# A change to a kernel

A Trainium2 kernel in raw Bass. Each change is traced through the code before it is run; then its result is given, and at the end why.

## The inputs

From the reference program:

~~~python
D_MODEL = 1024
BATCH = 1
SEQ = 256
DEPTH = 2
DEC_BATCH = 8
DEC_SEQ = 1
PAST_LEN = 1024
PAGE_SIZE = 128
N_A_LAYERS = DEPTH // 2
N_B_LAYERS = DEPTH - N_A_LAYERS
D_PLE = 256
D_FF = 2816
EPS = 1e-6
SSM_EXPAND = 2
D_INNER = SSM_EXPAND * D_MODEL
SSM_HEAD_DIM = 64
SSM_HEADS = D_INNER // SSM_HEAD_DIM
SSM_GROUPS = 8
HEADS_PER_GROUP = SSM_HEADS // SSM_GROUPS
D_STATE = 128
CONV_W = 4
CONV_DIM = D_INNER + 2 * SSM_GROUPS * D_STATE
SSD_CHUNK = 128
ATT_HEAD_DIM = 64
ATT_HEADS = D_MODEL // ATT_HEAD_DIM
ATT_KV_HEADS = 4
ATT_GROUP = ATT_HEADS // ATT_KV_HEADS
WINDOW = 128
Q_BLOCK = 128
ROPE_THETA = 10000.0
kernel_name = "yoco_mamba2_swa_sink_macaron_decoder_step"
F32 = jnp.float32
~~~

The reference program's inputs, by name, type and shape:

~~~text
x_prompt: float32 [1, 256, 1024]
x_sample: float32 [8, 1, 1024]
state_ssm: float32 [1, 8, 32, 64, 128]
state_conv: float32 [1, 8, 3, 4096]
cache_k: float32 [8, 128, 4, 64]
cache_v: float32 [8, 128, 4, 64]
p_prompt: float32 [2, 1, 256, 256]
p_sample: float32 [2, 8, 1, 256]
ffn1_norm: float32 [2, 1024]
ffn1_wi: float32 [2, 1024, 5632]
ffn1_wo: float32 [2, 2816, 1024]
mix_norm: float32 [2, 1024]
ffn2_norm: float32 [2, 1024]
ffn2_wi: float32 [2, 1024, 5632]
ffn2_wo: float32 [2, 2816, 1024]
ple_norm: float32 [2, 1024]
ple_gate: float32 [2, 1024, 1024]
ple_proj: float32 [2, 256, 1024]
ssm_in: float32 [1, 1024, 6176]
ssm_conv_w: float32 [1, 4, 4096]
ssm_conv_b: float32 [1, 4096]
ssm_dt_bias: float32 [1, 32]
ssm_a_log: float32 [1, 32]
ssm_d: float32 [1, 32]
ssm_norm: float32 [1, 2048]
ssm_out: float32 [1, 2048, 1024]
kv_norm: float32 [1024]
w_kv: float32 [1024, 512]
k_norm: float32 [64]
w_q: float32 [1, 1024, 1024]
q_norm: float32 [1, 64]
attn_sinks: float32 [1, 16]
w_o: float32 [1, 1024, 1024]
~~~

## The kernel

This version passes the check below. Parts that the changes do not touch are left out, as marked.

~~~python
from contextlib import ExitStack
import numpy as np
import concourse.bass as bass
from concourse import mybir
F32 = mybir.dt.float32
F32R = mybir.dt.float32r
ACT = mybir.ActivationFunctionType
ALU = mybir.AluOpType
AX = mybir.AxisListType
P = 128
D = 1024
KT = D // P
# ... lines 13 to 16 left out
EPS = 1e-6
# ... lines 18 to 31 left out
U0 = {}
for _name, _n in STAGES:
    U0[_name] = sum(n for _, n in STAGES[:len(U0)])
A0, _a = {}, 0
for _name, _n in STAGES:
    A0[_name] = _a
    if not (_name[:3] in ("f1o", "f2o") or _name in ("sout", "o")):
        _a += 4 * _n if _name[:2] == "pp" else _n
A0["end"] = _a
BSTAGE = {"f1o0": 0, "sout": 1, "f2o0": 2, "f1o1": 3, "o": 4, "f2o1": 5}
NORM = {"f1i0": 0, "sin": 1, "f2i0": 2, "pg0": 3, "f1i1": 4, "q": 5, "f2i1": 6, "pg1": 7}
POOLED = ["sin", "f2i0", "pg0", "f1i1", "q", "f2i1", "pg1"]
XREADY = {"f1i0": 0, "sin": 8, "f2i0": 16, "pg0": 24, "f1i1": 32, "q": 40, "f2i1": 48, "pg1": 56}
HREADY = {"f1o0": 0, "sout": FT, "f2o0": FT + XT, "f1o1": 2 * FT + XT, "o": 3 * FT + XT, "f2o1": 3 * FT + XT + 8}
C_ID, C_TRI, C_ONE, C_BLK, C_ROT, C_COS, C_SIN, C_MASK = 0, 128, 256, 384, 512, 640, 640 + N, 640 + 2 * N
C_IND, C_SEL = C_MASK + 384, C_MASK + 388
C_EPS = C_SEL + G
C_WIN = C_EPS + 1
C_EPQ = C_WIN + 38
C_SGN = C_EPQ + 1
NC_ = C_SGN + 1
G_F1, G_MIX, G_F2, G_PLE, G_KV = 0, 16, 32, 48, 64
V_CW, V_CB, V_D, V_NG, V_ALOG, V_DTB, V_KN, V_QN, V_SINKD, V_SINK = 72, 200, 232, 248, 264, 265, 266, 267, 268, 269
V_QS = 269 + AH
NV = V_QS + 1
DT_STEPS = 10
ATANH = (0.14006083166778943, 0.14000885871391391, 0.20010764547514603, 0.33333208128558084)
Z_FIRST = [0, 1, 2]
Z_AFTER = {0: [3, 4], 1: [5], 2: [6], 3: [7], 4: [8], 5: [9], 6: [10], 7: [11, 12, 13, 14, 15]}
SIN = [("dt", 0)] + [("z", _t) for _t in Z_FIRST]
for _g in range(G):
    SIN += [("conv", 4 * _g + _k) for _k in range(4)] + [("z", _t) for _t in Z_AFTER[_g]]
CONV_TILE = [t_ for _g in range(G) for t_ in (16 + _g, 24 + _g, 2 * _g, 2 * _g + 1)]
LAST_CONV = [SIN.index(("conv", 4 * _g + 3)) for _g in range(G)]
PRE_AT = 7
CHUNK_AT = [14, 17, 21, 25, 30, 35, 41, 46]
DEC_CONV_AT = [e_ + 1 for e_ in LAST_CONV]
DEC_SILU_AT = [e_ + 2 for e_ in LAST_CONV]
DEC_PROD_AT = [14] + [e_ + 3 for e_ in LAST_CONV[1:]]
DEC_AT = [16, 19, 23, 27, 32, 37, 43, 46]
GATE_AT = [19, 22, 26, 30, 36, 46, 48, 50]
NORM_AT = [t_ + 1 for t_ in GATE_AT]
SUMS_AT = [t_ + (g_ in (1, 3, 4)) for g_, t_ in enumerate(NORM_AT)]
ROOT_AT = [SUMS_AT[3], NORM_AT[7]]
APPLY_AT = 43
SLOTS = ROOT_AT[1] + 1
SPREAD_AT = [7, 8]
H0_BUF = [0, 1, 2, 0, 1, 2, 1, 1]
H0_FIRST = {9: 1, 13: 2}
H0_NEXT = {0: 3, 1: 4, 2: 5, 4: 6, 6: 7}
def sin_bank(j):
    return j if j < 4 else j + 1 if j < 7 else (j + 1) % 2
def h0_turn(g):
    return H0_BUF[:g + 1].count(H0_BUF[g])
def late_unit(n):
    if n < 17:
        return U0["f2i0"] + 10 + 2 * n
    if n < 40:
        return U0["pp0"] + n - 17
    return U0["f1i1"] + 4 + 5 * (n - 40) // 3
PAIRS = 8
Q_ROUNDS = [U0["q"] // RING, (U0["q"] + 6 + PAIRS) // RING + 1]
# ... lines 94 to 100 stand in the diff
    return base + j + 4 * i, (base + j) // RING + i, (base + j) % RING
def trunk_kernel(nc, weights, xT, g1, pT, cst, vec, convst, ssm0, kcT, vc_in, ck, cv,
                 y_out, ssm_p, conv_t, kv_p, ssm_s, conv_h, k_old, v_old, kv_new):
    dtx_rows = nc.dram_tensor("dtx_rows", (G, SEQS * 256), F32, kind="Internal").ap()
    stat_rows = nc.dram_tensor("stat_rows", (G, N), F32, kind="Internal").ap()
    with ExitStack() as ctx:
        def sb(name, shape, dt=F32):
            return ctx.enter_context(nc.sbuf_tensor(name, shape, dt))
        def sem(name):
            return ctx.enter_context(nc.semaphore(name))
        raw = sb("raw", [P, RING, UNIT])
        whi = sb("whi", [P, RING, UNIT], F32R)
        wlo = sb("wlo", [P, RING, UNIT], F32R)
        x = sb("x", [P, KT, N])
        xh = sb("xh", [P, KT, N], F32R)
        xl = sb("xl", [P, KT, N], F32R)
        sq = sb("sq", [P, KT * N])
        with nc.sbuf_tensor("under", [P, 2 * FT * N], F32) as under:
            h0buf = [under[:, o:o + 2048] for o in (0, 8 * N, 22 * N)]
            xraw = under[:, 16 * N:16 * N + 4 * 268].rearrange("p (k n) -> p k n", k=4)
            cbb = [under[:, 16 * N + 1072 + 256 * b:16 * N + 1328 + 256 * b] for b in range(2)]
            ones0, eps0, gain0 = under[:, 43 * N:43 * N + P], under[:, 43 * N + P:43 * N + P + 1], under[:, 43 * N + 132:43 * N + 132 + KT]
            isc = under[:, 40 * N:40 * N + 256]
            crow = under[:, 40 * N + 256:40 * N + 512]
            c_pad = [under[:, 40 * N + 512 + 258 * b:40 * N + 770 + 258 * b] for b in range(2)]
            late_b5 = under[:, 36 * N:36 * N + 2048]
            probs = [under[:, 8 * N + 768 * b:8 * N + 768 * b + 768].rearrange("p (b n) -> p b n", b=2) for b in range(2)]
            spread_q = under[:, 30 * N:35 * N]
            q_swap, sin_q = [under[:, (41 + b) * N:(42 + b) * N] for b in range(2)], under[:, 43 * N:44 * N]
            probs_t = [under[:, 8 * N + 1536 + 768 * b:8 * N + 2304 + 768 * b].rearrange("p (b n) -> p b n", b=2) for b in range(2)]
        hh = sb("hh", [P, FT, N], F32R)
        hl = sb("hl", [P, FT, N], F32R)
        xact = sb("xact", [P, CT, N])
        with nc.sbuf_tensor("xh2", [P, KT, N], F32R) as xh2, nc.sbuf_tensor("xl2", [P, KT, N], F32R) as xl2:
            pass
        zs = sb("zs", [P, XT, N])
        ph = sb("ph", [P, 2, N], F32R)
        pl = sb("pl", [P, 2, N], F32R)
        gu = sb("gu", [P, 4, N])
        rstd = sb("rstd", [P, N])
        cs = sb("cs", [P, NC_])
        vs = sb("vs", [P, NV])
        avec = sb("avec", [P, 1])
        gsq = sb("gsq", [P, 2, N])
        small = sb("small", [P, 1024])
        bank = [ctx.enter_context(nc.psum_tensor(f"bank{b}", [P, 512], F32)) for b in range(4)]
        scores_ = ctx.enter_context(nc.psum_tensor("bank45", [P, 2, 512], F32))
        bank += [scores_[:, 0, :], scores_[:, 1, :]]
        turned = ctx.enter_context(nc.psum_tensor("bank67", [P, 2, 512], F32))
        bank += [turned[:, 0, :], turned[:, 1, :]]
        ident, tri, ones = cs[:, C_ID:C_ID + P], cs[:, C_TRI:C_TRI + P], cs[:, C_ONE:C_ONE + P]
        eps = cs[:, C_EPS:C_EPS + 1]
        blk, rot = cs[:, C_BLK:C_BLK + P], cs[:, C_ROT:C_ROT + P]
        cosT, sinT, mask = cs[:, C_COS:C_COS + N], cs[:, C_SIN:C_SIN + N], cs[:, C_MASK:C_MASK + 384]
        sq3 = sq[:, :].rearrange("p (k n) -> p k n", k=KT)
        raw_landed = [sem(f"raw_landed{s}") for s in range(RING)]
        hi_ready = sem("hi_ready")
        lo_ready = sem("lo_ready")
        unit_used = sem("unit_used")
        a_free = sem("a_free")
        b_done = sem("b_done")
        b_free = sem("b_free")
        xh_ready = sem("xh_ready")
        xl_ready = sem("xl_ready")
        sq_ready = sem("sq_ready")
        sq_pair = sem("sq_pair")
        sums_done = sem("sums_done")
        std_ready = sem("std_ready")
        silu_done = sem("silu_done")
        h_ready = sem("h_ready")
        hh_ready = sem("hh_ready")
        hl_ready = sem("hl_ready")
        w_init = sem("w_init")
        gain_landed = sem("gain_landed")
        x_pair = [sem(f"x_pair{h}") for h in range(4)]
        half_landed = [sem(f"half_landed{s}") for s in range(2)]
# ... lines 177 to 183 stand in the diff
        ph_ready = sem("ph_ready")
        pl_ready = sem("pl_ready")
        pj_done = sem("pj_done")
        sig_done = sem("sig_done")
        dve_step = sem("dve_step")
        pool_step = sem("pool_step")
        stored = sem("stored")
        x_final = sem("x_final")
        conv_first = sem("conv_first")
        conv_sum = sem("conv_sum")
        conv_act = sem("conv_act")
        dt_d_step = sem("dt_d_step")
        dt_a_step = sem("dt_a_step")
        dec_sum = sem("dec_sum")
        dec_act = sem("dec_act")
        dec_pad = sem("dec_pad")
        pre_p = sem("pre_p")
        pre_d = sem("pre_d")
        pre_a = sem("pre_a")
        pre_const = sem("pre_const")
        hist_ready = sem("hist_ready")
        tail_copied = sem("tail_copied")
        dec_prod = sem("dec_prod")
        dec_copied = sem("dec_copied")
        dec_sel = sem("dec_sel")
        dec_read = sem("dec_read")
        dec_y = sem("dec_y")
        dtx_tr = sem("dtx_tr")
        dtx_row = sem("dtx_row")
        dtx_out = sem("dtx_out")
        h0_landed = [sem(f"h0_landed{b}") for b in range(3)]
        h0_used = sem("h0_used")
        ssd_in = sem("ssd_in")
        ssd_diff = sem("ssd_diff")
        ssd_sel = sem("ssd_sel")
        ssd_read = sem("ssd_read")
        ssd_exp = sem("ssd_exp")
        mask_set = sem("mask_set")
        ssd_mm = sem("ssd_mm")
        ssd_cb = sem("ssd_cb")
        ssd_part = sem("ssd_part")
        ssd_carry = sem("ssd_carry")
        ssd_isc = sem("ssd_isc")
        ssd_tr = sem("ssd_tr")
        ssd_y = sem("ssd_y")
        tok_ready = sem("tok_ready")
        z_silu = sem("z_silu")
        gated = sem("gated")
        gated_sq = sem("gated_sq")
        gated_pair = sem("gated_pair")
        gated_sum = sem("gated_sum")
        gated_std = sem("gated_std")
        stat_ready = sem("stat_ready")
        stat_out = sem("stat_out")
        stat_in = sem("stat_in")
        gn_ready = sem("gn_ready")
        st_out = [sem("st_out0"), sem("st_out1")]
        conv_out = sem("conv_out")
        late_a_in = [sem("late_a_in0"), sem("late_a_in1")]
        late_b_in = [sem("late_b_in0"), sem("late_b_in1")]
        late_scaled = sem("late_scaled")
        late_outer = sem("late_outer")
# ... lines 246 to 351 left out
        def link(eng, step, count, ins):
            count[0] += 1
            ins.then_inc(step, 1)
            eng.wait_ge(step, count[0])
        @block.sync
        def _(sp):
            sp.dma_start(gain0, g1).then_inc(gain_landed, 16)
            for h in range(4):
                sp.dma_start(x[:, 2 * h:2 * h + 2, :], xT[:, 2 * h:2 * h + 2, :]).then_inc(x_pair[h], 16)
# ... lines 361 to 371 left out
                    sp.dma_start(cs[:, :], cst).then_inc(init, 16)
                    sp.dma_start(convs, convst).then_inc(init, 16)
                    sp.dma_start(vs[:, :], vec).then_inc(w_init, 16)
            def load_rounds(first, last):
                with sp.Fori(first, last) as i:
                    for s in range(RING):
                        sp.wait_ge(lo_ready, i * RING + (s - RING + 1))
                        sp.dma_start(raw[:, s, :], weights[bass.ds(i * RING + s, 1)].rearrange("u p n -> p (u n)")).then_inc(raw_landed[s], 16)
            def swap_query(t):
                sp.wait_ge(a_free, A0["q"] + t + 1 + 4)
                if t >= 4:
                    sp.wait_ge(q_sin, t - 1)
                for b in range(4):
                    to, fr = 32 * b, 32 * (b ^ 1)
                    sp.dma_start(q_swap[t % 2][to:to + 32, :], qf[fr:fr + 32, t, :]).then_inc(q_swapped[t % 2], 16)
            load_rounds(2, Q_ROUNDS[0])
            for u in range(Q_ROUNDS[0] * RING, Q_ROUNDS[1] * RING):
                if u - 6 - U0["q"] in range(2, PAIRS):
                    swap_query(u - 6 - U0["q"])
                sp.wait_ge(lo_ready, u - RING + 1)
                sp.dma_start(raw[:, u % RING, :], weights[u]).then_inc(raw_landed[u % RING], 16)
            load_rounds(Q_ROUNDS[1], NU // RING)
            for u in range(NU // RING * RING, NU):
                sp.wait_ge(lo_ready, u - RING + 1)
                sp.dma_start(raw[:, u % RING, :], weights[u]).then_inc(raw_landed[u % RING], 16)
            for m in range(KT):
                sp.wait_ge(x_final, KT + m + 1)
                if m < KT - 1:
                    sp.dma_start(y_out[:, m, :], x[:, m, :]).then_inc(stored, 16)
                else:
                    sp.dma_start(y_out[:, m, 0:N // 2], x[:, m, 0:N // 2]).then_inc(stored, 16)
                    sp.wait_ge(x_final, KT + m + 2)
                    sp.dma_start(y_out[:, m, N // 2:N], x[:, m, N // 2:N]).then_inc(stored, 16)
            sp.wait_ge(stored, 16 * KT + 16)
        @block.tensor
        def _(pe):
            pe.sem_inc(unit_used, RING)
            def warm_up():
                pe.wait_ge(warm_ready, 1)
                for _ in range(WARM):
                    pe.matmul(bank[7][:, 0:N], hh[:, 0, 0:P], hh[:, 0, :], start=True, stop=True)
            def split_products(out, w, tile, rh, rl, start, stop):
                c = slice(tile * P, tile * P + P)
                pe.matmul(out, whi[:, w, c], rh, start=start, stop=False)
                pe.matmul(out, whi[:, w, c], rl, start=False, stop=False)
                return pe.matmul(out, wlo[:, w, c], rh, start=False, stop=stop)
            def unit_a(stage, i, j, b_wait=None, x_wait=False, rh=xh, rl=xl, kv_wait=False, banks=4):
                u, _, s = unit(U0[stage], i, j)
                out = bank[(A0[stage] + j) % banks]
                pe.wait_ge(lo_ready, u + 1)
                pe.wait_ge(a_free, A0[stage] + j + 4 * i + 5 - banks)
                if b_wait is not None:
                    pe.wait_ge(b_free, 8 * b_wait + (A0[stage] + j) % 4 + 1)
                for k in range(KT):
                    if x_wait:
                        pe.wait_ge(xl_ready, XREADY[stage] + k + 1)
                    if kv_wait:
                        pe.wait_ge(kvl_ready, k + 1)
                    mm = split_products(out[:, 0:N], s, k, rh[:, k, :], rl[:, k, :], k == 0, k == KT - 1)
                mm.then_inc(unit_used, 1)
            def sums(stage, b_wait=None):
                if stage == "sin":
                    pe.wait_ge(init, 32)
                if stage == "f1i0":
                    pe.wait_ge(first_sum, 1)
                else:
                    pe.wait_ge(sq_pair, 7 * POOLED.index(stage) + 7)
                if b_wait is not None:
                    pe.wait_ge(b_free, 8 * b_wait + 5)
                if stage == "q":
                    for c in range(2):
                        mm = pe.matmul(bank[4][:, c:c + 1], sq3[:, 0, 128 * c:128 * c + 128], cs[:, C_EPQ:C_EPQ + 1], start=True, stop=True)
                    mm.then_inc(sums_done, 1)
                    return
                pe.matmul(bank[4][:, 0:N], ones0 if stage == "f1i0" else ones, sq3[:, 0, :], start=True, stop=True).then_inc(sums_done, 1)
            def unit_pair(stage, b_wait, sums_inside=True, rh=xh, rl=xl):
                u = U0[stage]
                banks_ = [(A0[stage] + j) % 4 for j in range(2)] if stage not in ("sin", "q") else [0, 1]
                for j in range(2):
                    pe.wait_ge(a_free, A0[stage] + j + 1)
                    if b_wait is not None:
                        pe.wait_ge(b_free, 8 * b_wait + banks_[j] + 1)
                pe.wait_ge(lo_ready, u + 2)
                if stage == "f1i1":
                    tile = lambda k: slice(k * P, k * P + P)
                    for k in range(KT):
                        pe.wait_ge(xh_ready, XREADY[stage] + k + 1)
                        for j in range(2):
                            for w in (whi, wlo):
                                pe.matmul(bank[banks_[j]][:, 0:N], w[:, (u + j) % RING, tile(k)], rh[:, k, :], start=k == 0 and w is whi, stop=False)
                    for k in range(KT):
                        pe.wait_ge(xl_ready, XREADY[stage] + k + 1)
                        for j in range(2):
                            mm = pe.matmul(bank[banks_[j]][:, 0:N], whi[:, (u + j) % RING, tile(k)], rl[:, k, :], start=False, stop=k == KT - 1)
                    mm.then_inc(unit_used, 2)
                    return
                for k in range(KT):
                    if sums_inside and k == KT - 1:
                        sums(stage, b_wait)
                    pe.wait_ge(xl_ready, XREADY[stage] + k + 1)
                    for j in range(2):
                        mm = split_products(bank[banks_[j]][:, 0:N], (u + j) % RING, k, rh[:, k, :], rl[:, k, :], k == 0, k == KT - 1)
                mm.then_inc(unit_used, 2)
            def first_units(stage, b_wait, rh=xh, rl=xl):
                if stage == "f1i0":
                    pe.wait_ge(a_free, A0[stage] + 2)
                    for h in range(KT // 2):
                        for j in range(2):
                            if h == 0:
                                pe.wait_ge(first_lo, j + 1)
                            if h == KT // 4:
                                pe.wait_ge(lo_ready, j + 1)
                            for k in (2 * h, 2 * h + 1):
                                pe.wait_ge(xl_ready, XREADY[stage] + k + 1)
                                mm = split_products(bank[j][:, 0:N], j, k, rh[:, k, :], rl[:, k, :], k == 0, k == KT - 1)
                    mm.then_inc(unit_used, 2)
                    unit_a(stage, 0, 2)
                    sums(stage)
                    unit_a(stage, 0, 3)
                    return
                unit_pair(stage, b_wait, stage != "f1i1", rh, rl)
                if stage == "f1i1":
                    sums(stage)
                for j in (2, 3):
                    unit_a(stage, 0, j, b_wait, rh=rh, rl=rl)
            def first_units_p(stage, b_wait):
                unit_pair(stage, b_wait)
                for j in range(2, KT):
                    unit_a(stage, 0, j)
            def query_unit(t, tiles=range(KT)):
# ... lines 502 to 525 left out
            def turn(t):
# ... lines 527 to 540 left out
                for c in range(2):
                    mm = pe.matmul(bank[2][:, 264 + 2 * c:266 + 2 * c], sq3[:, t, 128 * c:128 * c + 128], blk[:, 0:P:64], start=True, stop=True)
# ... lines 543 to 926 left out
        def _(act):
            steps = [0]
# ... lines 929 to 959 left out
            def square_x(m):
                act.activation(sq3[:, m, :], x[:, m, :], ACT.Square).then_inc(sq_ready, 1)
# ... lines 962 to 971 left out
            def root(stage):
                act.wait_ge(sums_done, NORM[stage] + 1)
                act.activation(rstd[:, :], bank[4][:, 0:N], ACT.Sqrt, scale=1.0 / D, bias=eps0 if stage == "f1i0" else eps).then_inc(std_ready, 1)
# ... lines 975 to 1052 left out
            for m in range(KT):
                if m % 2 == 0:
                    act.wait_ge(x_pair[m // 2], 16)
# ... lines 1056 to 1065 left out
            for m in range(POOL_SQUARES, KT):
# ... lines 1067 to 1261 left out
            def query_square(t):
# ... lines 1263 to 1266 left out
                act.activation(sq3[:, t, :], bank[QUERY_BANK[t]][:, 0:N], ACT.Square).then_inc(head_sq, 1)
# ... lines 1268 to 1349 left out
        def _(dve):
            steps = [0]
# ... lines 1352 to 1369 left out
            def add_b(stage, n, scale, gain, after):
                b = BSTAGE[stage]
                for m in range(KT):
# ... lines 1373 to 1376 left out
                    dve.scalar_tensor_tensor(out=x[:, m, :], in0=bank[m][:, 0:N], scalar=scale, in1=x[:, m, :],
                                             op0=ALU.mult, op1=ALU.add).then_inc(b_free, 1)
# ... lines 1379 to 1383 left out
            def row_factor(stage):
                dve.wait_ge(std_ready, NORM[stage] + (NORM[stage] < NORM["q"]))
                link(dve, dve_step, steps, dve.reciprocal(rstd[:, :], rstd[:, :]))
# ... lines 1387 to 1456 left out
            def gates(gate, layer, gain):
                def gated_add(j):
                    t_ = gu[:, j % 4, :]
                    dve.wait_ge(sig_done, KT * layer + j + 1)
                    link(dve, dve_step, steps, dve.tensor_tensor(t_, t_, pj[layer][j], ALU.mult))
                    dve.tensor_tensor(x[:, j, :], x[:, j, :], t_, ALU.add).then_inc(x_final, 1)
                row_factor(gate)
                if gain is None:
# ... lines 1465 to 1481 left out
                    for n_, h in enumerate(halves):
                        dve.wait_ge(last_gated, n_ + 1)
                        dve.tensor_tensor(x[:, KT - 1, h], x[:, KT - 1, h], t_[:, h], ALU.add).then_inc(x_final, 1)
# ... lines 1485 to 1492 left out
                if gain is not None:
                    for j in range(KT):
                        low_x(j, gain, XREADY["f1i1"], xh2, xl2)
                for j in (6, 7):
                    ahead(gate, 0, j)
            def low_kv(m):
                dve.wait_ge(kvh_ready, m + 1)
                dve.scalar_tensor_tensor(out=xl[:, m, :], in0=x[:, m, :], scalar=vs[:, G_KV + m:G_KV + m + 1],
                                         in1=xh[:, m, :].bitcast(F32), op0=ALU.mult, op1=ALU.subtract).then_inc(kvl_ready, 1)
            def low_p(layer):
                dve.wait_ge(ph_ready, layer + 1)
                dve.tensor_tensor(pl[:, :, :], gsq[:, :, :], ph[:, :, :].bitcast(F32), ALU.subtract).then_inc(pl_ready, 1)
            def key_norm():
                dve.wait_ge(k_std, 1)
                link(dve, dve_step, steps, dve.reciprocal(gu[:, 2:4, :], gu[:, 2:4, :]))
                for j in range(2):
                    dve.scalar_tensor_tensor(out=kf[:, j, :], in0=kf[:, j, :], scalar=vs[:, V_KN:V_KN + 1], in1=gu[:, 2 + j, :],
                                             op0=ALU.mult, op1=ALU.mult).then_inc(k_norm, 1)
            def key_rope():
                dve.wait_ge(k_rot, 1)
                dve.tensor_tensor(gu[:, 2, :], bank[6][:, 0:N], sinT, ALU.mult)
                link(dve, dve_step, steps, dve.tensor_tensor(gu[:, 3, :], bank[7][:, 0:N], sinT, ALU.mult))
                dve.wait_ge(k_cos, 2)
                for j in range(2):
                    dve.tensor_tensor(kf[:, j, :], gu[:, j, :], gu[:, 2 + j, :], ALU.add).then_inc(k_roped, 1)
            def head_mean(t):
                dve.wait_ge(rot_done, t + 1)
                if t >= 2:
                    dve.wait_ge(r_ready, t - 1)
                if t == PAIRS - 1:
                    dve.tensor_scalar(row_m, bank[2][:, 300:301], 64 * EPS * EPS, None, ALU.add)
                dve.tensor_tensor(m5[:, 0:4] if t == PAIRS - 1 else m4[t % 2], bank[2][:, 264:268], eps4, ALU.add).then_inc(m_ready, 1)
            def rope_sin(t):
                if t == 0:
                    dve.wait_ge(k_roped, 2)
                if t < 2:
                    dve.tensor_tensor(gu[:, 2 + t % 2, :], bank[2][:, 0:N], sinT, ALU.mult).then_inc(q_sin, 1)
                else:
                    dve.wait_ge(q_swapped[t % 2], 64 * (t // 2))
                    dve.tensor_tensor(gu[:, 2 + t % 2, :], q_swap[t % 2], sin_q, ALU.mult).then_inc(q_sin, 1)
            def rope_add(t):
                dve.wait_ge(q_cos, t + 1)
                dve.wait_ge(q_sin, t + 1)
                dve.tensor_tensor(qf[:, t, :], gu[:, t % 2, :], gu[:, 2 + t % 2, :], ALU.add).then_inc(roped, 1)
            dve.sem_inc(a_free, 4)
            dve.memset(hh[:, 0, :].bitcast(F32), 0.0).then_inc(warm_ready, 1)
            dve.wait_ge(gain_landed, 16)
            for m in range(KT):
                if m % 2 == 0:
                    dve.wait_ge(x_pair[m // 2], 16)
                dve.wait_ge(xh_ready, m + 1)
                dve.scalar_tensor_tensor(out=xl[:, m, :], in0=x[:, m, :], scalar=gain0[:, m:m + 1], in1=xh[:, m, :].bitcast(F32),
                                         op0=ALU.mult, op1=ALU.subtract).then_inc(xl_ready, 1)
                if m == 1:
                    for u in range(2):
                        dve.wait_ge(first_hi, u + 1)
                        dve.tensor_tensor(wlo[:, u, 0:HALF], raw[:, u, 0:HALF], whi[:, u, 0:HALF].bitcast(F32), ALU.subtract).then_inc(first_lo, 1)
                if m == 3:
                    for u in range(2):
                        dve.wait_ge(hi_ready, u + 1)
                        dve.tensor_tensor(wlo[:, u, HALF:UNIT], raw[:, u, HALF:UNIT], whi[:, u, HALF:UNIT].bitcast(F32), ALU.subtract).then_inc(lo_ready, 1)
            low_unit(*unit(0, 0, 2))
# ... lines 1555 to 1563 stand in the diff
            add_b("f1o0", FT, 0.5, G_MIX, "sin")
            dve.memset(xraw[:, :, 0:3], 0.0)
            t_, e_, m_, r_, q_, s2_, a_ = (xact[:, 8 + k, 0:66] for k in range(7))
            n_dt = [0]
            def dt_step(ins):
                link(dve, dt_d_step, n_dt, ins)
            def dt_take():
                dve.wait_ge(unit_used, U0["sin"] + 1 + RING)
                for q in range(4):
                    r, c = slice(32 * q, 32 * q + 32), slice(66 * q, 66 * q + 66)
                    ins = dve.tensor_tensor(t_[r], bank[0][r, c], rstd[r, c], ALU.mult)
                ins.then_inc(a_free, 1)
            def dt_series(ks):
                for k in ks:
                    dt_step(dve.scalar_tensor_tensor(out=a_, in0=a_, scalar=k, in1=s2_, op0=ALU.add, op1=ALU.mult))
            def dt_start():
                dve.wait_ge(dt_a_step, 5)
                dt_step(dve.reciprocal(r_, r_))
                dt_step(dve.tensor_tensor(q_, e_, r_, ALU.mult))
                dt_step(dve.tensor_tensor(s2_, q_, q_, ALU.mult))
                dt_step(dve.tensor_scalar(a_, s2_, ATANH[0], None, ALU.mult))
            def dt_end():
                dt_step(dve.scalar_tensor_tensor(out=a_, in0=a_, scalar=1.0, in1=q_, op0=ALU.add, op1=ALU.mult))
                dt_step(dve.scalar_tensor_tensor(out=a_, in0=a_, scalar=2.0, in1=m_, op0=ALU.mult, op1=ALU.add))
                dt_step(dve.tensor_scalar(t_, a_, avec[:, :], -1.0, ALU.mult, ALU.mult))
                assert n_dt[0] == DT_STEPS
            def conv_in(s_, c):
                if c >= 4:
                    dve.wait_ge(tail_copied, c - 3)
                take(xraw[:, c % 4, 3:3 + N], "sin", s_)
            def conv_taps(c):
                out, xr = xact[:, CONV_TILE[c], 0:T], xraw[:, c % 4, :]
                dve.wait_ge(conv_first, c + 1)
                for k in range(3):
                    if k > 0:
                        dve.wait_ge(conv_sum, 3 * c + k)
                    dve.scalar_tensor_tensor(out=out, in0=xr[:, k:k + T], scalar=vs[:, V_CW + CT * k + c:V_CW + CT * k + c + 1], in1=out,
                                             op0=ALU.mult, op1=ALU.add).then_inc(conv_sum, 1)
            def z_take(s_, t):
                if t == 8:
                    dve.wait_ge(hist_ready, 1)
                    dve.wait_ge(conv_out, 16)
                take(zs[:, t, :], "sin", s_)
            def pre_tokens():
                dve.wait_ge(pre_p, 1)
                for c in range(2):
                    dve.tensor_copy(dtT[c], bank[4][:, 64 * c + 32:64 * c + 64])
                    ins = dve.tensor_copy(da4[c].rearrange("p (k h) -> p k h", k=4), bank[4][:, 64 * c:64 * c + 32].unsqueeze(1).to_broadcast([P, 4, HEADS]))
                ins.then_inc(pre_d, 1)
                for k in (0, 32):
                    ins = dve.tensor_tensor(dgl[k:k + 32], ident[k:k + 32, k:k + 32].unsqueeze(1).to_broadcast([32, SEQS, HEADS]),
                                            dd[k:k + 32, T:N].unsqueeze(2).to_broadcast([32, SEQS, HEADS]), ALU.mult)
                ins.then_inc(pre_d, 1)
            def pre_sums():
                dve.wait_ge(pre_p, 2)
                cum_ps = bank[5][:, 0:128].rearrange("p (c k h) -> p c k h", c=2, k=2)
                dve.tensor_copy(tok[:, :, 0, :], cum_ps[:, :, 0, :])
                link(dve, dve_step, steps, dve.tensor_copy(tok[:, :, 2, :], cum_ps[:, :, 1, :]))
                dve.tensor_tensor(tok[:, :, 1, :], tok[:, :, 2, :], tok[:, :, 0, :], ALU.subtract).then_inc(pre_d, 1)
                dve.wait_ge(pre_a, 1)
                for k in (32, 96):
                    ins = dve.tensor_tensor(cum4[k:k + 32], bank[2][k:k + 32, 0:256], cum4[k:k + 32].bitcast(F32), ALU.subtract)
                link(dve, dve_step, steps, ins)
# ... lines 1627 to 1659 left out
            def carry(k):
# ... lines 1661 to 1668 left out
                link(dve, dve_step, steps, dve.tensor_tensor(by_head(h1), by_head(h1), heads(tok[:, 1, 2, 4 * g:4 * g + 4]), ALU.mult))
                if g >= 2:
                    dve.wait_ge(st_out[g % 2], 16 * (g // 2))
                dve.tensor_tensor(state[:, g % 2, :], h1, bank[3][:, 0:256], ALU.add).then_inc(ssd_carry, 1)
# ... lines 1673 to 1675 left out
            def finish(g):
                dve.wait_ge(ssd_tr, g + 1)
                for n_ in range(2):
                    xt_ = xact[:, 2 * g + n_, 0:T]
                    ins = dve.scalar_tensor_tensor(out=xt_, in0=xt_, scalar=vs[:, V_D + 2 * g + n_:V_D + 2 * g + n_ + 1],
                                                   in1=bank[6][:, 256 * n_:256 * n_ + 256], op0=ALU.mult, op1=ALU.add)
# ... lines 1682 to 1784 left out
            def decode_products():
                dve.wait_ge(roped, PAIRS)
                dve.wait_ge(dec_key, 1)
                for b in range(2):
                    ins = dve.tensor_tensor(by_half(prod, b), qf[:, :, T:N].rearrange("p (k i) s -> p k s i", k=2),
                                            own_k[b].unsqueeze(3).to_broadcast([P, 2, SEQS, 4]), ALU.mult)
                ins.then_inc(dec_d, 1)
            def decode_maxima():
                dve.wait_ge(dec_p, 1)
                dve.wait_ge(r_ready, PAIRS)
                link(dve, dve_step, steps, dve.tensor_scalar(dS, bank[0][:, 0:129], row_r, None, ALU.mult))
                link(dve, dve_step, steps, dve.tensor_reduce(dm[:, 0:1], dS, AX.X, ALU.max))
                link(dve, dve_step, steps, dve.tensor_scalar(dm[:, 0:1], dm[:, 0:1], vs[:, V_SINKD:V_SINKD + 1], None, ALU.max))
# ... lines 1798 to 1801 left out
            def decode_outputs():
                dve.wait_ge(dec_p, 3)
                for b in range(2):
                    hs = slice(64 * b, 64 * b + 64)
                    by_row = lambda a: a.rearrange("p (k s i) -> p k s i", k=2, s=SEQS)
                    link(dve, dve_step, steps, dve.tensor_tensor(by_row(od[hs, :]), by_half(bank[0][hs, 384:512], b),
                                                                 vf[hs, :, T:N].unsqueeze(3).to_broadcast([64, 2, SEQS, 4]), ALU.mult))
                    ins = dve.tensor_tensor(o32[hs].rearrange("p (k i) s -> p k s i", k=2), by_row(od[hs, :]), by_row(bank[0][hs, 0:64]), ALU.add)
                ins.then_inc(dec_d, 1)
            def decode_prob():
                dve.wait_ge(dec_a, 1)
                link(dve, dve_step, steps, dve.tensor_tensor(dm[:, 4:5], dm[:, 2:3], dm[:, 3:4], ALU.add))
                link(dve, dve_step, steps, dve.reciprocal(dm[:, 4:5], dm[:, 4:5]))
                link(dve, dve_step, steps, dve.tensor_scalar(dP, dP, dm[:, 4:5], None, ALU.mult))
                dve.tensor_scalar(dgP, ident, dP[:, 128:129], None, ALU.mult).then_inc(dec_d, 1)
            def maxima(t):
# ... lines 1818 to 1820 left out
                link(dve, dve_step, steps, dve.tensor_reduce(mx[p][:, 2:4], scores_[:, :, 128:384], AX.X, ALU.max))
                dve.wait_ge(r_ready, t + 1)
                link(dve, dve_step, steps, dve.scalar_tensor_tensor(out=mx[p], in0=mx[p], scalar=-1.0, in1=r4[:, 4 * t:4 * t + 4], op0=ALU.mult, op1=ALU.mult))
# ... lines 1824 to 1826 left out
            def probabilities(t):
                p = t % 2
                dve.wait_ge(s_exp, t + 1)
                link(dve, dve_step, steps, dve.tensor_tensor(rr[p], rs[p], es[p], ALU.add))
                link(dve, dve_step, steps, dve.reciprocal(rr[p], rr[p]))
# ... lines 1832 to 1837 left out
                              vs[:, V_SINK:V_SINK + AH].rearrange("p (t b) -> p t b", t=PAIRS).unsqueeze(2).to_broadcast([P, PAIRS, 2, 2]), -1.0, None, ALU.mult)
            dve.wait_ge(sums_done, NORM["q"] + 1)
            link(dve, dve_step, steps, dve.tensor_scalar(eps4.rearrange("p (c b) -> p c b", c=2), bank[4][:, 0:2].unsqueeze(2).to_broadcast([P, 2, 2]),
                                                         64 * EPS * EPS, None, ALU.add))
            key_rope()
            head_mean(0)
            rope_sin(0)
            rope_add(0)
            for s_ in range(3, PAIRS):
                maxima(s_ - 3)
                if s_ == 3:
                    head_mean(1)
                rope_sin(s_ - 2)
                rope_add(s_ - 2)
                if s_ >= 5:
                    low_o(s_ - 5)
                ahead("q", 0, s_ - 3)
                probabilities(s_ - 3)
                head_mean(s_ - 1)
            maxima(5)
            rope_sin(6)
            rope_add(6)
            low_o(3)
            head_mean(7)
            ahead("q", 0, 5)
            probabilities(5)
            rope_sin(7)
            rope_add(7)
            maxima(6)
            decode_products()
            low_o(4)
            probabilities(6)
            decode_maxima()
            low_o(5)
            maxima(7)
            decode_prob()
            decode_turned()
            probabilities(7)
            low_o(6)
            ahead("q", 0, 6)
            decode_outputs()
            dve.wait_ge(dec_o, 1)
            dve.tensor_tensor(hl[:, 0:KT, T:N], o32, hh[:, 0:KT, T:N].bitcast(F32), ALU.subtract).then_inc(dec_l, 1)
            ahead("q", 0, 7)
            low_o(7)
            ahead("pp1", 0, 0)
            ahead("pp1", 0, 1)
            ahead_all("o", 8)
            add_b("o", 8, 1.0, G_F2 + 8, "f2i1")
            ffn_in("f2i1", "f2o1", 3)
            ahead_all("f2o1", FT)
            add_b("f2o1", FT, 0.5, G_PLE + 8, "pg1")
            gates("pg1", 1, None)
        @block.gpsimd
        def _(pool):
            steps = [0]
            def add_squares(stage):
                n = 7 * POOLED.index(stage)
                first = squares(stage)
                for m in range(1, KT):
                    pool.wait_ge(sq_ready, first + m + 1)
                    if m > 1:
                        pool.wait_ge(sq_pair, n + m - 1)
# ... lines 1901 to 1913 stand in the diff
            pool.dma_start(v_old, cv).then_inc(old_out, 16)
            pool.wait_ge(init, 32)
            pool.wait_ge(w_init, 16)
            pool.dma_start(conv_h, convs[:, :, 1:3, :]).then_inc(conv_out, 16)
            add_squares("sin")
            pool.wait_ge(sums_done, 2)
            pool.dma_start(h0buf[0], ssm0[0]).then_inc(h0_landed[0], 16)
            taps = lambda k, g0, g1: vs[:, V_CW + CT * k + 4 * g0:V_CW + CT * k + 4 * g1].unsqueeze(2).to_broadcast([P, 4 * (g1 - g0), SEQS])
            link(pool, pool_step, steps, pool.tensor_tensor(hist, convs[:, :, 0, :], taps(0, 0, G), ALU.mult))
            link(pool, pool_step, steps, pool.tensor_tensor(hist, hist, vs[:, V_CB:V_CB + CT].unsqueeze(2).to_broadcast([P, CT, SEQS]), ALU.add))
            for k in (1, 2):
                link(pool, pool_step, steps, pool.tensor_tensor(hwork, convs[:, :, k, :], taps(k, 0, G), ALU.mult))
                ins = pool.tensor_tensor(hist, hist, hwork, ALU.add)
                if k == 1:
                    link(pool, pool_step, steps, ins)
            ins.then_inc(hist_ready, 1)
            pool.wait_ge(hist_ready, 1)
            pool.tensor_copy(ident_r, ident)
            link(pool, pool_step, steps, pool.tensor_scalar(mask_r, tri, -1.0, 1e30, ALU.add, ALU.mult))
            for c in range(2):
                link(pool, pool_step, steps, pool.tensor_copy(diffR[c][64:128].rearrange("p (k l) -> p k l", k=4),
                                                              cs[64:128, C_IND:C_IND + 4].unsqueeze(2).to_broadcast([64, 4, P])))
                ins = pool.tensor_copy(diffL[c][0:64], ones[0:64])
                link(pool, pool_step, steps, ins) if c == 0 else ins.then_inc(pre_const, 1)
            pool.wait_ge(pre_const, 1)
            def tail_copy(s_, c):
                pool.wait_ge(a_free, A0["sin"] + s_ + 1 + 4)
                pool.tensor_copy(tailraw[:, c, :], xraw[:, c % 4, T:T + 3 + SEQS]).then_inc(tail_copied, 1)
            def dec_conv(g):
                pool.wait_ge(tail_copied, 4 * g + 4)
                if g >= 2:
                    pool.wait_ge(dec_act, g - 1)
                link(pool, pool_step, steps, pool.tensor_tensor(dsum[g % 2], tailraw[:, 4 * g:4 * g + 4, 3:3 + SEQS], taps(3, g, g + 1), ALU.mult))
                pool.tensor_tensor(dsum[g % 2], dsum[g % 2], hist[:, 4 * g:4 * g + 4, :], ALU.add).then_inc(dec_sum, 1)
            def dec_products(g):
                pool.wait_ge(dec_act, g + 1)
                if g == 0:
                    pool.wait_ge(pre_a, 3)
                tiles = slice(2 * g, 2 * g + 2)
                pool.tensor_tensor(t1d[:, tiles, :], dact[:, g, 2:4, :], vs[:, V_D + 2 * g:V_D + 2 * g + 2].unsqueeze(2).to_broadcast([P, 2, SEQS]), ALU.mult)
                pool.tensor_tensor(dtx_d[:, g].rearrange("p s t -> p t s"), dact[:, g, 2:4, :], dt_d[:, tiles, :], ALU.mult)
                pool.tensor_tensor(bc_d[:, g, :], dact[:, g, 0, :], dact[:, g, 1, :], ALU.mult).then_inc(dec_prod, 1)
            def dec_outputs(g):
                tiles = slice(2 * g, 2 * g + 2)
                pool.wait_ge(dec_read, g + 1)
                link(pool, pool_step, steps, pool.tensor_tensor(t1d[:, tiles, :], t1d[:, tiles, :], w1[g % 2], ALU.add))
                pool.tensor_tensor(xact[:, tiles, T:N], t1d[:, tiles, :], w2[g % 2], ALU.add).then_inc(dec_y, 1)
            def pair_squares(g):
                pool.wait_ge(gated_sq, g + 1)
                pool.tensor_tensor(gsq[:, 0, :], gsq[:, 0, :], gsq[:, 1, :], ALU.add).then_inc(gated_pair, 1)
            def stats_out(b):
                pool.wait_ge(stat_ready, b + 1)
                pool.dma_start(stat_rows[4 * b:4 * b + 4, :], st[0:P:32, :]).then_inc(stat_out, 16)
            def stats_in(b):
                pool.wait_ge(stat_out, 16 * (b + 1))
                pool.dma_start(xact[:, 8 * b:8 * b + 8:2, :], stat_rows[4 * b:4 * b + 4, :].unsqueeze(0).to_broadcast([P, 4, N])).then_inc(stat_in, 16)
            for s_ in range(SLOTS):
                if s_ in NORM_AT[:G - 1]:
                    pair_squares(NORM_AT.index(s_))
                if s_ == 9:
                    pool.memset(c_pad[0], 0.0)
# ... lines 1975 to 2016 left out
            def late_piece(n):
# ... lines 2018 to 2026 left out
                else:
                    pool.wait_ge(late_scaled, 4 * q + k - 3)
                    pool.wait_ge(late_outer, 8 * q + 2 * (k - 3))
                    pool.tensor_tensor(part, part, late_b(q)[:, cols], ALU.add).then_inc(late_sum, 1)
# ... lines 2031 to 2047 left out
            link(pool, pool_step, steps, pool.memset(minus_half, -0.5))
# ... lines 2049 to 2057 left out
            link(pool, pool_step, steps, pool.memset(spread_q[:, 0:1024], 0.0))
            add_squares("q")
            pool.wait_ge(sq_pair, 7 * POOLED.index("q") + 7)
            pool.tensor_copy(mean_dec.rearrange("p (r s i) -> p r s i", s=SEQS, i=4), sq3[:, 0, T:N].unsqueeze(1).unsqueeze(3).to_broadcast([P, 4, SEQS, 4])).then_inc(dec_mean, 1)
# ... lines 2062 to 2068 left out
            def inverse_root(r, m, u, n, done):
                link(pool, pool_step, steps, pool.tensor_tensor(r, m, minus_half[:, 0:n], ALU.pow))
                link(pool, pool_step, steps, pool.tensor_tensor(u, r, r, ALU.mult))
                link(pool, pool_step, steps, pool.tensor_tensor(u, u, m, ALU.mult))
                link(pool, pool_step, steps, pool.tensor_scalar(u, u, -0.5, 1.5, ALU.mult, ALU.add))
# ... lines 2074 to 2089 left out
            for t in range(PAIRS - 1):
                pool.wait_ge(m_ready, t + 1)
                inverse_root(r4[:, 4 * t:4 * t + 4], m4[t % 2], u5[:, 0:4], 4, r_ready)
                if t == 5:
                    pool.wait_ge(head_sq, PAIRS)
                    for b in range(2):
                        ins = pool.tensor_scalar(sq_dec.rearrange("p (k b s i) -> p b k i s", k=2, b=2, s=SEQS)[:, b],
                                                 sq3[:, :, T:N].rearrange("p (k i) s -> p k i s", k=2), blk[:, 64 * b:64 * b + 1], None, ALU.mult)
# ... lines 2098 to 2127 left out
def constants():
# ... lines 2129 to 2146 left out
    c[:, C_EPS] = EPS
    c[:, C_EPQ] = 64 * EPS / D
# ... lines 2149 to 2151 left out
def kernel(**inputs):
# ... lines 2153 to 2193 left out
    ins = {k: nc.dram_tensor(k, v_.shape, mybir.dt.from_np(v_.dtype), kind="ExternalInput").ap() for k, v_ in arrays.items()}
# ... lines 2195 to 2214 left out
~~~

## The check

Each version is built for the chip and then run in the instruction-level simulator with its race detector on. The run must end, and the outputs must be finite and agree with the reference within bounds. A version can fail by a data race, a semaphore race, a deadlock, NaN or inf, wrong values, a read of memory that it has not written, or a refusal by the build. The simulator fills memory that was never written with NaN and refuses most reads of bytes that still belong to an earlier tile.

## Change 1, to the kernel above

~~~diff
--- before.py
+++ after.py
@@ -94,7 +94,7 @@
 QUERY_BANK = [0, 1, 3, 1, 0, 1, 0, 1]
 EMBED_BANK = [0, 1, 2, 1, 2, 1, 6, 5]
 FIRST_EMBED_BANK = [4, 5, 6, 7] + [(A0["pp0"] + _m) % 4 for _m in range(4)]
-POOL_SQUARES = 3
+POOL_SQUARES = 0
 def squares(stage):
     return 8 * NORM[stage] - POOL_SQUARES
 def unit(base, i, j):
@@ -177,7 +177,6 @@
         first_hi = sem("first_hi")
         first_lo = sem("first_lo")
         warm_ready = sem("warm_ready")
-        first_part = sem("first_part")
         first_sum = sem("first_sum")
         init = sem("init")
         p_landed = sem("p_landed")
@@ -1555,9 +1554,10 @@
             rest = sq3[:, POOL_SQUARES, :]
             for m in range(POOL_SQUARES + 1, KT):
                 dve.wait_ge(sq_ready, m - POOL_SQUARES + 1)
-                link(dve, dve_step, steps, dve.tensor_tensor(rest, rest, sq3[:, m, :], ALU.add))
-            dve.wait_ge(first_part, 1)
-            dve.tensor_tensor(sq3[:, 0, :], sq3[:, 0, :], rest, ALU.add).then_inc(first_sum, 1)
+                if m == KT - 1:
+                    dve.tensor_tensor(rest, rest, sq3[:, m, :], ALU.add).then_inc(first_sum, 1)
+                else:
+                    link(dve, dve_step, steps, dve.tensor_tensor(rest, rest, sq3[:, m, :], ALU.add))
             low_unit(*unit(0, 0, 3))
             ffn_in("f1i0", "f1o0", 0)
             ahead_all("f1o0", FT)
@@ -1901,13 +1901,6 @@
                     pool.tensor_tensor(sq3[:, 0, :], sq3[:, 0, :], sq3[:, m, :], ALU.add).then_inc(sq_pair, 1)
             pool.memset(ones0, 1.0)
             pool.memset(eps0, EPS)
-            for m in range(POOL_SQUARES):
-                if m % 2 == 0:
-                    pool.wait_ge(x_pair[m // 2], 16)
-                link(pool, pool_step, steps, pool.tensor_tensor(sq3[:, m, :], x[:, m, :], x[:, m, :], ALU.mult))
-                if m > 0:
-                    ins = pool.tensor_tensor(sq3[:, 0, :], sq3[:, 0, :], sq3[:, m, :], ALU.add)
-                    link(pool, pool_step, steps, ins) if m < POOL_SQUARES - 1 else ins.then_inc(first_part, 1)
             pool.wait_ge(unit_used, 6 + RING)
             pool.dma_start(k_old, ck).then_inc(old_out, 16)
             pool.wait_ge(unit_used, 14 + RING)
~~~

### Trace

1. The diff, hunk by hunk.
 - Hunk 1: `POOL_SQUARES` goes 3 to 0. It feeds `squares(stage)`, the ACT loop `range(POOL_SQUARES, KT)`, and DVE's `rest` and loop bounds.
 - Hunk 2: semaphore `first_part` is no longer allocated.
 - Hunk 3: on DVE, `rest` becomes `sq3[:, 0, :]`. The loop runs m = 1..7, the last add increments `first_sum`, and the wait on `first_part` goes.
 - Hunk 4: on Pool, the three squares, their two sums and the `first_part` increment go. `memset(ones0)` and `memset(eps0)` stay, now directly followed by `pool.wait_ge(unit_used, 6 + RING)`.

2. Counts on `sq_ready`. Before, ACT's first stage gave 8 − 3 = 5 increments, so `squares("sin")` = 8·1 − 3 = 5. Now `for m in range(POOL_SQUARES, KT)` gives m = 0..7, so 8 increments if each trip issues one square as `square_x` does, and `squares("sin")` = 8. For "sin", `add_squares` waits at m = 1 for 8 + 1 + 1 = 10, the second square of that stage, and at m = 7 for 16, the eighth. For "f2i0", NORM is 2, so the base is 16 and the waits run 18..24. The counts shift together. The body of the ACT loop (1067 on) is left out, so any other literal there cannot be checked.

3. DVE's new sum. `rest = sq3[:, 0, :]`.
 - m = 1 waits `sq_ready >= 2`: tiles 0 and 1 have been squared by ACT, in order on one strict FIFO engine. The add is linked through `dve_step`.
 - m = 4 waits for 5 and follows the linked add of m = 3.
 - m = 7 waits for 8, follows the linked m = 6, and increments `first_sum` to 1 on its own completion.

 Does the last add need a link? The next instruction is `low_unit(*unit(0, 0, 3))`, which works on weight units. The reader of `sq3[:, 0]`, PE, waits `first_sum >= 1`. The sum therefore reaches PE complete, over all eight tiles and in the tile `sums` reads.

4. Is the input of ACT's extra squares ready? `square_x(m)` reads `x[:, m, :]`. ACT earlier runs `for m in range(KT)` with `act.wait_ge(x_pair[m // 2], 16)` on even m. If the squares follow in the same stream, all four pairs have landed by then. Tiles 0 to 2 are ordinary [P, N] SBUF operands, as are tiles 3 to 7, and legal for ACT. That place closes on the printed waits.

5. Deleted names. `first_part` appears in the printed text in the allocation, the DVE wait and the Pool increment. All three are removed. The diff deletes the allocation deliberately, and no other printed line names it. One semaphore fewer strains nothing.

6. The removed Pool block: what else did it carry? List of waits and signals that go:
 - Pool's waits on `x_pair[0]` and `x_pair[1]`. No later Pool line printed nearby reads x, so nothing there depends on them.
 - The links on `pool_step`. `steps` is a running count, so later links restart from a lower number consistently.
 - The increment `ins.then_inc(first_part, 1)`, which came after `pool.memset(ones0, 1.0)` and `pool.memset(eps0, EPS)` in Pool's program order and after several linked instructions.

 DVE's wait on `first_part` and its `first_sum` then passed that on to PE.

7. Question: who now orders the write of `ones0` before its reader? Writer: `pool.memset(ones0, 1.0)`, with no `then_inc`. Reader: in `sums("f1i0")`, `pe.matmul(bank[4][:, 0:N], ones0 if stage == "f1i0" else ones, sq3[:, 0, :], ...)`, preceded only by `pe.wait_ge(first_sum, 1)`, as `b_wait` is None.

 `first_sum` comes from DVE, whose adds wait on `sq_ready` from ACT and on `dve_step`. PE's earlier waits in `first_units` are `a_free`, `first_lo`, `lo_ready` and `xl_ready`. The printed increments are DVE's, for `lo_ready` and `first_lo` as for `xl_ready`, and the starting `a_free` comes from DVE's `sem_inc`.

8. Could Pool signal anything between the memsets and that matmul? The Pool stream up to its next wait is printed: `steps`, the definition of `add_squares`, two memsets, then `pool.wait_ge(unit_used, 6 + RING)`. No increment stands there.

 `unit_used` starts at RING through `pe.sem_inc`. Units 0 and 1 add 2 and unit 2 adds 1 before `sums(stage)`, so the count is RING + 3 when the matmul is issued. Pool passes its wait only at RING + 6, which PE reaches after `sums`. Hence no later Pool increment can precede the matmul, and no unseen line of another engine can have learned of the memset from Pool. The edge is absent on every schedule.

9. The engines are independent processors that meet only through semaphores, as the Trainium skill's architecture page states, so an early memset in time is no order. The memset may well finish many microseconds before the matmul, in which case the values are right, but the accesses to `under[:, 43 * N:43 * N + P]` stay unordered.

10. The same for `eps0`. ACT's `root("f1i0")` waits `sums_done >= 1` and reads `bias=eps0`. `sums_done` comes from the PE matmul of step 7, which knows nothing of Pool. The write `pool.memset(eps0, EPS)` is unordered with that read too. This is a second instance of the same loss.

11. Other outcomes. No wait is left without its increments, so nothing printed hangs: Pool's wait for RING + 6 is met by PE independently of Pool. A read of unwritten `ones0` would need the memset to be later than the squares, the weight loads and three units, which is unlikely since it is Pool's first instruction. The build has no new operand to refuse.

12. Forecast: the sum and its counts hold, but the removed `first_part` chain was the only edge from Pool's memsets of `ones0` and `eps0` to PE and ACT. The race detector should first report PE's read of `ones0` against Pool's memset, on every schedule. The `eps0` read ranks second, and a read of unwritten memory is only a remote possibility.

Verdict before the run: it fails with a data race (chance of passing: 4 in 100).

### Result

The version failed with a data race.

~~~text
RaceCondition: Single-core race (core 0)
READ(under) without proper synchronization with prior op WRITE(under) which is Pool instruction #5, but this READ is only synchronized with Pool instructions through #4.
Prior Instruction I-10462 :  PL Memset out=[dt.float32@under_set+11352:[[11616, 128], [1, 128]]] mode=Const constant=1065353216 
Current Instruction I-381 :  PE Matmult wait:S[first_sum]>=1 out=[dt.float32@bank45_set:[[1024, 128], [1, 264]]] in=[dt.float32@sq_set:[[2112, 128], [1, 264]], dt.float32@under_set+11352:[[11616, 128], [1, 128]]] start_tensor_calc=True stop_tensor_calc=True tile_size=(128, 128) tile_position=(0, 0)  update:S[sums_done]++1
~~~

## Why change 1 failed

Another version passed the same check. Against the failing version:

~~~diff
--- before.py
+++ after.py
@@ -177,6 +177,7 @@
         first_hi = sem("first_hi")
         first_lo = sem("first_lo")
         warm_ready = sem("warm_ready")
+        ones_set = sem("ones_set")
         first_sum = sem("first_sum")
         init = sem("init")
         p_landed = sem("p_landed")
@@ -433,6 +434,7 @@
                     pe.wait_ge(init, 32)
                 if stage == "f1i0":
                     pe.wait_ge(first_sum, 1)
+                    pe.wait_ge(ones_set, 1)
                 else:
                     pe.wait_ge(sq_pair, 7 * POOLED.index(stage) + 7)
                 if b_wait is not None:
@@ -1900,7 +1902,7 @@
                         pool.wait_ge(sq_pair, n + m - 1)
                     pool.tensor_tensor(sq3[:, 0, :], sq3[:, 0, :], sq3[:, m, :], ALU.add).then_inc(sq_pair, 1)
             pool.memset(ones0, 1.0)
-            pool.memset(eps0, EPS)
+            pool.memset(eps0, EPS).then_inc(ones_set, 1)
             pool.wait_ge(unit_used, 6 + RING)
             pool.dma_start(k_old, ck).then_inc(old_out, 16)
             pool.wait_ge(unit_used, 14 + RING)
~~~

The rule: a read of `ones0` needs a semaphore path from Pool's memset; program order on another engine gives none. The code and the message show it, and the Trainium skill's architecture page says the engines are independent and meet only through semaphores.

`pool.memset(ones0, 1.0)` carries no increment. Before the change the chain ran Pool links, `first_part`, DVE's wait, `first_sum`, PE. The diff deletes the increment and the wait, so `first_sum` now comes from ACT's squares and DVE's adds alone. PE's `pe.wait_ge(first_sum, 1)` therefore covers Pool only through #4, while I-10462, the memset at offset 11352 (43 × 264, the start of `ones0`), is #5. I-381 reads it.

The repair puts `.then_inc(ones_set, 1)` on `pool.memset(eps0, EPS)` and adds `pe.wait_ge(ones_set, 1)`. It is a real edge: both memsets span all partitions, so each Q7 core finishes its share of `ones0` before `eps0`, and completion needs all eight cores. ACT's read of `eps0` is ordered too, through `sums_done`, so the passing version has no second fault.

On a chip, not run: nothing holds PE back, but the memset comes early and PE's work before it is long, so harm is possible.

The trace in hindsight. Steps 6 to 8 decided it: the removed block listed, then Pool's stream searched for any other signal before RING + 3 reaches RING + 6. The counts 10, 16, 18..24, 2, 5, 8 and RING + 3 recompute correctly.

Step 11 is false where it says of the memset "it is Pool's first instruction"; the message numbers it #5, and only in the printed Pool block is it first.

Step 2's count rests on ACT's left-out loop body, as it says; step 9's "many microseconds" is a guess. The result settles the `ones0` read. The `eps0` read of step 10 is not named by the message, but it follows from the code and the repair orders it.

To carry over. When a change removes a producer block and its semaphore, check which earlier unsignalled writes on that engine, such as memsets of constants, reached their readers only through it.
